# A change to a kernel

A Trainium2 kernel in raw Bass. Each change is traced through the code before it is run; then its result is given, and at the end why.

## The inputs

From the reference program:

~~~python
D_MODEL = 2048
BATCH = 1
SEQ = 256
DEPTH = 1
MIX_WIDTH = D_MODEL
RWKV_WIDTH = MIX_WIDTH // 2
RWKV_HEAD = 64
RWKV_HEADS = RWKV_WIDTH // RWKV_HEAD
DECAY_LORA = 64
AAA_LORA = 64
GATE_LORA = 160
RWKV_LN_EPS = 64e-5
ATT_WIDTH = MIX_WIDTH - RWKV_WIDTH
ATT_HEAD = 128
ATT_HEADS = ATT_WIDTH // ATT_HEAD
ATT_KV_HEADS = 2
IDX_HEADS = 16
IDX_HEAD = 64
TOPK_MAX = 256
Q_BLOCK = 128
ROPE_THETA = 500000.0
N_MEM = 256
CROSS_HEADS = 4
CROSS_HEAD = 128
D_FF = 4 * D_MODEL
NORM_EPS = 1e-5
RWKV_SPLITS = (RWKV_WIDTH, RWKV_WIDTH, RWKV_WIDTH, DECAY_LORA, AAA_LORA, GATE_LORA)
ATT_SPLITS = (ATT_WIDTH, ATT_KV_HEADS * ATT_HEAD, ATT_KV_HEADS * ATT_HEAD,
              IDX_HEADS * IDX_HEAD, IDX_HEAD, IDX_HEADS)
RWKV_COLS = sum(RWKV_SPLITS)
ATT_COLS = sum(ATT_SPLITS)
IN_COLS = RWKV_COLS + ATT_COLS
CHUNK = 64
N_META = 16
HEAD_DIM = 128
SB_HEADS = 8
FOX_HEADS = 8
SB_WIDTH = SB_HEADS * HEAD_DIM
FOX_WIDTH = FOX_HEADS * HEAD_DIM
MIX_WIDTH_2 = SB_WIDTH + FOX_WIDTH
def setup_inputs(seed=0):
    out = dict(first_inputs(seed))
    for name, value in second_inputs(seed + 1).items():
        if name != "x":
            out[name + "_2"] = value
    return out
def setup_inputs(seed=0):
    import zlib
    import numpy as np
    out = dict(_drawn_inputs(seed))
    spreads = {}
    factors = {'lnx_w': 3.428,
     'lnx_b': 3.432,
     'norm_cross': 7.908,
     'norm_mem': 5.568,
     'fox_q_gain_2': 5.643,
     'fox_k_gain_2': 6.148,
     'sb_out_gain_2': 8.11,
     'fox_out_gain_2': 13.262,
     'norm_ffn_2': 7.985}
    for name, (base, spread) in spreads.items():
        noise = np.random.default_rng([zlib.crc32(name.encode()), seed]).standard_normal(out[name].shape)
        drawn = base * np.exp(spread * noise) if base else spread * noise
        out[name] = jnp.asarray(drawn.astype(out[name].dtype))
    for name, factor in factors.items():
        out[name] = (out[name] * factor).astype(out[name].dtype)
    return out
~~~

## The kernel

This version passes the check below. Parts that the changes do not touch are left out, as marked.

~~~python
import numpy as np
import concourse.bass as bass
from concourse import mybir
from concourse.alu_op_type import AluOpType as ALU
from contextlib import ExitStack
FP32 = mybir.dt.float32
I32 = mybir.dt.int32
U32 = mybir.dt.uint32
FP32R = mybir.dt.float32r
ACT = mybir.ActivationFunctionType
AX = mybir.AxisListType.X
P = 128
D = 2048
SEQ = 256
TILES = SEQ // P
META = 16
CTX = META + SEQ
SLABS = D // P
FF = 4 * D
R_W, R_HEAD = 1024, 64
# ... lines 21 to 23 left out
A_W, A_HEAD, A_HEADS, A_KV = 1024, 128, 8, 2
I_HEADS, I_HEAD = 16, 64
# ... lines 26 to 32 left out
E_HEADS, E_TOP, N_KEYS = 8, 16, 128
# ... lines 34 to 43 left out
CHUNK = 512
SLOTS = 4
SLOT_SLABS = 2
PARTS = 4
AHEAD = 3
# ... lines 49 to 54 left out
class Product:
    def __init__(self, name, w, k, col0, widths, tok, per_body, lo=META, hi=CTX, row0=0, packed=False, near=False):
        self.name, self.w, self.k, self.col0, self.widths, self.tok = name, w, k, col0, widths, tok
        self.row0, self.slabs = row0, k // P
        self.per_body, self.bodies = per_body, len(widths) // per_body
        self.lo, self.hi, self.packed, self.near = lo, hi, packed, near
        self.tiles = k // (P * SLOT_SLABS)
        self.turns = self.tiles * per_body // SLOTS
# ... lines 63 to 68 left out
    def slab(self, i, c, n):
        return i * (self.per_body * self.slabs) + (self.slab0 + c * self.slabs + n)
# ... lines 71 to 73 left out
def lay_out(products):
    turn, slab, used = 0, 0, [0] * 8
# ... lines 76 to 80 left out
class Chain:
    def __init__(self, eng, sem):
        self.eng, self.sem, self.n = eng, sem, 0
    def __call__(self, ins):
        self.n += 1
        ins.then_inc(self.sem, 1)
        self.eng.wait_ge(self.sem, self.n)
        return self.n
def build(nc, A, out):
    with ExitStack() as ctx:
        sems = {}
        def sem(name):
            if name not in sems:
                sems[name] = ctx.enter_context(nc.semaphore(name))
            return sems[name]
        TOTAL = 53120
        X0 = 14816
        XN, RING = SLABS * CTX, SLOTS * SLOT_SLABS * CHUNK
# ... lines 99 to 104 stand in the diff
        for name, off, n in (("w_hi", RING, PARTS * CHUNK), ("w_lo", RING + PARTS * CHUNK, PARTS * CHUNK),
                             ("x_hi", X0, XN), ("x_lo", X0 + XN, XN),
                             ("hid_hi", BASE, FF * SEQ // 2 // P), ("hid_lo", BASE + FF * SEQ // 2 // P, FF * SEQ // 2 // P),
                             ("mem_hi", MEM_AT, TILES * D), ("mem_lo", MEM_AT + TILES * D, TILES * D),
                             ("logit_hi", LOGIT_AT, SLABS * HEADS2), ("logit_lo", LOGIT_AT + SLABS * HEADS2, SLABS * HEADS2), ("", TOTAL, 0)):
            if off > place:
                ctx.enter_context(nc.sbuf_tensor(f"space_{place}", [P, off - place], FP32))
            if n:
                parts[off] = ctx.enter_context(nc.sbuf_tensor(name, [P, n], FP32R))
# ... lines 114 to 117 left out
        def at(off, *shape):
            n = 1
            for s in shape:
                n *= s
            assert off + n <= TOTAL, (off, n)
            v = zone_all[:, off - BASE:off - BASE + n] if off >= BASE else lasting[:, off:off + n]
            assert off >= BASE or off + n <= BASE
            if len(shape) == 2:
                v = v.rearrange("p (a b) -> p a b", a=shape[0])
            if len(shape) == 3:
                v = v.rearrange("p (a b c) -> p a b c", a=shape[0], b=shape[1])
            return v
        def part_at(off, *shape):
            n = shape[0] * shape[1]
            return parts[off][:, 0:n].rearrange("p (a b) -> p a b", a=shape[0])
# ... lines 133 to 143 left out
        ident = take(P)
# ... lines 145 to 150 left out
        diag_at = top[0]
# ... lines 152 to 154 left out
        small = take(552)
# ... lines 156 to 158 left out
        base = top[0]
        assert base == BASE
        bank = lambda k: acc[:, k, :]
# ... lines 162 to 211 left out
        spots = [X0 + i * n4 for i in range(7)] + [x_rest + 3 * R_W + i * n4 for i in range(3)]
# ... lines 213 to 277 left out
        sq_k, sq_q = flat(merged)[:, 0:HEADS2 * CTX], flat(fgate)
        FOX_PIECES = [(flat(fkT)[:, a:min(a + CHUNK, HEADS2 * CTX)], sq_k[:, a:min(a + CHUNK, HEADS2 * CTX)], 1)
                      for a in range(0, HEADS2 * CTX, CHUNK)]
# ... lines 281 to 283 left out
        fox_root = spare[:, 0:4 * CHUNK].rearrange("p (k c) -> p k c", k=4)
        piece_bank = lambda i: (7, 4, 5, 6)[i % 4]
# ... lines 286 to 325 stand in the diff
            Product("in0", w("w_in"), D, 0, [CHUNK] * 2, True, 2),
            Product("cross_k", w("w_kv_cross"), D, 0, [CHUNK], False, 1, 0, SEQ),
# ... lines 328 to 344 left out
            Product("query", w("peer_w_query_2"), D, 0, [CHUNK] * 4, False, 4),
        ):
# ... lines 347 to 352 stand in the diff
        acc_free = [sem(f"acc_free{i}") for i in range(8)]
        def chunk_done(eng, g, c, i=0):
            eng.wait_ge(slab_used, g.slab(i, c, g.slabs - 1) + PARTS + 1)
# ... lines 356 to 410 left out
        def loop(eng, n, body, first=0):
            if n == first + 1:
                body(first)
            elif n > first:
                with eng.Fori(first, n) as i:
                    body(i)
# ... lines 417 to 424 left out
        s_yr0, s_lnx, s_yv, s_ysd, s_yr, s_out = (sem(n) for n in (
# ... lines 426 to 434 left out
        def places(first, second, n, ahead):
            a, b = G[first], G[second]
            if n < 2 * a.slabs + ahead:
                return first, divmod(n, a.slabs)
            return second, divmod(n - 2 * a.slabs, b.slabs)
        def hooks(first, second, calls, ahead=0):
            found = {first: {}, second: {}}
            for n, f in sorted(calls, key=lambda e: e[0]):
                name, key = places(first, second, n, ahead)
                before = found[name].get(key)
                found[name][key] = f if before is None else (lambda f=f, before=before: (before(), f()))
# ... lines 446 to 465 stand in the diff
        def _(sp):
            def load_params():
                chunk_done(sp, G["cross_v"], 0)
                sp.dma_start(w0, A["w_decay0"][0].partition_broadcast(P)).then_inc(s_par, 16)
                for n, name in enumerate(("a0", "k_k", "k_a")):
                    sp.dma_start(params[:, n], A[name][0].partition_broadcast(P)).then_inc(s_par, 16)
            def stream(g):
                rows = g.w.rearrange("(s p) n -> p s n", p=P)
                def body(i):
                    for c in range(g.per_body):
# ... lines 476 to 478 left out
                        for j in range(g.tiles):
                            slot = g.tile(i, c, j)[0]
                            if g.slab0 or c or j >= SLOTS:
                                sp.wait_ge(lo_ready, g.slab(i, c, SLOT_SLABS * (j + 1 - SLOTS)))
                            cols = bass.ds(i * (g.per_body * CHUNK) + g.col0 + c * CHUNK, width)
                            r0 = g.row0 // P + SLOT_SLABS * j
                            sp.dma_start(ring[:, slot, :, 0:width], rows[:, r0:r0 + SLOT_SLABS, cols]
                                         ).then_inc(tile_full[slot], 16)
                loop(sp, g.bodies, body)
            for t in range(TILES):
                sp.dma_start(h[:, t], A["x"][0, t * P:(t + 1) * P, :]).then_inc(s_x, 16)
            sp.wait_ge(s_rows0, 1)
            for row, rows, name in GAIN_ROWS:
                sp.dma_start(gain_rows[row:row + rows], A[name][0].rearrange("(s p) -> s p", p=P)).then_inc(s_gain, 16)
            sp.dma_start(gain_rows[BIAS_ROW:BIAS_ROW + 1, 0:HEADS2], A["b_forget_2"]).then_inc(s_gain, 16)
            for g in G.values():
                stream(g)
# ... lines 496 to 506 stand in the diff
            step = Chain(pool, s_pool)
            def keep(m, pattern, base, cm, cmp=ALU.is_ge, fill=0.0):
                return step(pool.affine_select(out=m, in_=m, pattern=pattern, base=base,
# ... lines 510 to 514 left out
            def rests(*names, after={}):
                for name in names:
                    g = G[name]
                    def body(i):
                        for c in range(g.per_body):
                            width = g.widths[c]
                            for s in range(g.slabs):
                                slot, k = g.tile(i, c, s // SLOT_SLABS)[0], s % PARTS
                                pool.wait_ge(hi_ready, g.slab(i, c, s) + 1)
                                pool.tensor_tensor(w_lo[:, k, 0:width], ring[:, slot, s % SLOT_SLABS, 0:width],
                                                   w_hi[:, k, 0:width].bitcast(FP32), ALU.subtract).then_inc(lo_ready, 1)
                                if (c, s) in after:
                                    after[c, s]()
                    loop(pool, g.bodies, body)
# ... lines 529 to 610 left out
            pool.wait_ge(lo_ready, G["mix"].slab(0, 0, 0))
            rests("mix", "cross_q", "cross_o", "up0", "down0", "up1", "down1")
            for k in range(8):
                pool.wait_ge(acc_free[k], G["fox_kv"].used0[k] + 1)
            pool.dma_start(w_logit, A["w_in_2"][0].rearrange("(s p) n -> p s n", p=P)[:, :, 7 * W2:C_IN]).then_inc(s_meta, 16)
            step(pool.memset(pick[0:HEADS2], 0.0))
            keep(pick[0:HEADS2], [[-1, HEADS2], [0, P]], 0, 1, ALU.not_equal, 1.0)
            pool.memset(ones, 1.0).then_inc(s_c2, 1)
            pool.wait_ge(s_meta, 16)
# ... lines 620 to 652 stand in the diff
            def norm_start(name, src, rows=P, xn=xn):
                act.activation(xn[0:rows, 0], src(0), ACT.Square, accum_out=ssum[0:rows, 0:1]).then_inc(s_ss, 1)
            def norm_finish(name, src, rows=P, xn=xn):
# ... lines 656 to 659 left out
                act.activation(xn[0:rows, 0], src(0), ACT.Copy, scale=var[0:rows, 0:1]).then_inc(s_xn, 1)
# ... lines 661 to 663 left out
            def hi(g, i, c, s, width=None):
                width = width or g.widths[min(c, len(g.widths) - 1)]
                slot, turn = g.tile(i, c, s // SLOT_SLABS)
# ... lines 667 to 670 left out
            def round_and_read(g, read=lambda i, c: None, before_last=None, between={}, rounded=AHEAD, at_first={}):
# ... lines 672 to 693 left out
                last_hooks, done = (between, AHEAD) if g.bodies > 1 else ({**at_first, **between}, rounded)
# ... lines 695 to 1027 left out
            def square_heads(t, kind):
                act.wait_ge(a_done, (M_FOX if kind else M_SB) + (t + 1) * HEADS2)
                junk = spare[:, t * W2:(t + 1) * W2] if kind else fgate[:, t]
                act.activation(junk, merged[:, t, kind * W2:(kind + 1) * W2], ACT.Square,
                               accum_out=ssum[:, t:t + 1]).then_inc(s_ss, 1)
# ... lines 1033 to 1035 left out
            def round_fox(c, t):
# ... lines 1037 to 1039 left out
                for j in range(4):
                    last = act.activation(foxT[0][:, 4 * c + j, t * P:(t + 1) * P], src[:, j], ACT.Copy,
                                          scale=gains[:, 5, 8 + 4 * c + j:8 + 4 * c + j + 1])
# ... lines 1043 to 1068 left out
            def read_subkeys():
                for k in range(4):
                    act.wait_ge(s_sk, k + 1)
                    act.activation(subkT[:, 4 * k:4 * k + 4], bank(4 + k).rearrange("p (j c) -> p j c", j=4), ACT.Copy).then_inc(s_skT, 1)
            round_and_read(G["out2_sb"], between={(2, 5): read_subkeys})
            first_hooks = quick_norm("ffn", G["query"], xn3, 6, xn3[:, 0, 0:CHUNK])
            def read_scores(c):
                act.wait_ge(s_sp, c + 1)
                b = 4 * (c % 2)
                act.activation(scores[:, :, c * CHUNK:(c + 1) * CHUNK], acc[:, b:b + TILES], ACT.Copy).then_inc(s_sc, 1)
            round_and_read(G["query"], reader_T("query", (pqT, pqT[:, 8:16]), SEQ),
                           between={(c + 1, 12): lambda c=c: read_scores(c) for c in range(3)}, rounded=4, at_first=first_hooks)
            read_scores(3)
            def exp_gates(hx):
# ... lines 1083 to 1104 stand in the diff
            TT, TS, STT, RED = dve.tensor_tensor, dve.tensor_scalar, dve.scalar_tensor_tensor, dve.tensor_reduce
            def norm_scale(name, eps, rows=P, width=D, src=None, xn=xn, normed=None):
                tiles = norm_tiles[name]
                if src:
                    dve.drain()
                    dve.tensor_tensor_reduce(out=xn[:, 1], in0=src(1), in1=src(1), scale=1.0, scalar=0.0, op0=ALU.mult,
                                             op1=ALU.add, accum_out=ssum[:, 1:2]).then_inc(s_ss, 1)
                dve.wait_ge(s_ss, sums0[name] + tiles)
                TS(var[0:rows, 0:tiles], ssum[0:rows, 0:tiles], 1.0 / width, eps, ALU.mult, ALU.add).then_inc(s_var, 1)
# ... lines 1114 to 1118 left out
            def rest_turned(name, dst, gain, rows=P, tiles=TILES, slabs=SLABS, off=META, slab0=0):
                for t in range(tiles):
                    for k in range(slabs // 4):
# ... lines 1122 to 1124 left out
                        cols = slice(off + t * P, off + t * P + rows)
                        hi, lo = (x[:, 4 * k:4 * k + 4, cols] for x in dst)
# ... lines 1127 to 1552 left out
            def gate_heads(c, t):
                cols = slice(c * CHUNK, (c + 1) * CHUNK)
# ... lines 1555 to 1558 left out
            def rest_fox(c, t):
                dve.wait_ge(s_xh, g0["fox"] + 2 * c + t + 1)
                src = fox_bank(c, t).rearrange("p (s c) -> p s c", s=4)
                hi, lo = (x[:, 4 * c:4 * c + 4, t * P:(t + 1) * P] for x in foxT)
# ... lines 1563 to 1566 left out
            def add_chunk(g, c):
                chunk_done(dve, g, c)
                for t in range(TILES):
                    k = 2 * (c % 2) + t
                    cols = h[:, t, c * CHUNK:(c + 1) * CHUNK]
# ... lines 1572 to 1596 left out
            dve.wait_ge(s_erow, 32)
            dve.wait_ge(s_xn, xn0["ffn"] + 4)
            dve.wait_ge(s_xd, xd0["ffn"] + 4)
            for t in range(TILES):
                TT(hb[:, t], xn3[:, t], gain_row, ALU.mult).then_inc(s_hb, 1)
            b1 = best1.bitcast(FP32)
            i1 = bestf.bitcast(U32)
            jn = picked[:, 0].bitcast(U32)
            hi, lo = picked[:, 1].bitcast(U32), picked[:, 2].bitcast(U32)
# ... lines 1606 to 1611 stand in the diff
                w = work1[:, 0:src.shape[-1]]
                step(dve.match_replace(w, val[:, 0:8], src, TAKEN))
                step(dve.max(val[:, 8:16], w))
                step(dve.max_index(idx[:, 8:16], val[:, 8:16], w))
            cw = lambda t: coef[:, t].rearrange("p (h k) -> p h k", h=E_HEADS)
            pair = best1.rearrange("p (h q) a -> p h q a", q=2)
            lists = bestf.rearrange("p (h q) a -> p h q a", q=2)
            def choose(t, c):
                hs, ks, js = slice(2 * c, 2 * c + 2), slice(4 * c, 4 * c + 4), slice(2 * c * E_TOP, 2 * (c + 1) * E_TOP)
                shape = [P, 2, E_TOP, E_TOP]
                rows = hot[:, js]
                cand = rows.rearrange("p (h a) b -> p h a b", h=2)
                flat = rows.rearrange("p a b -> p (a b)")
                for k in range(4 * c, 4 * c + 4):
                    best16(best1[:, k], i1[:, k], scores[:, t, k * N_KEYS:(k + 1) * N_KEYS])
                step(TT(cand, pair[:, hs, 0].unsqueeze(3).to_broadcast(shape), pair[:, hs, 1].unsqueeze(2).to_broadcast(shape), ALU.add))
                for e in range(2):
                    j = (2 * c + e) * E_TOP
                    best16(best2[:, t, 2 * c + e], jn[:, j:j + E_TOP], flat[:, e * 256:(e + 1) * 256])
                ins = TT(cw(t)[:, hs], best2[:, t, hs], best2[:, t, hs, 0:1].to_broadcast([P, 2, E_TOP]), ALU.subtract)
                if c % 2:
                    ins.then_inc(s_bs, 1)
                TS(hi[:, js], jn[:, js], 4, None, ALU.logical_shift_right)
                TS(lo[:, js], jn[:, js], 15, None, ALU.bitwise_and)
                step(dve.tensor_copy(bestf[:, ks], i1[:, ks]))
                step(dve.tensor_copy(picked[:, 1:3, js], picked[:, 1:3, js].bitcast(U32)))
                for q_ in range(2):
                    at_ = picked[:, 1 + q_, js].rearrange("p (h k) -> p h k", h=2).unsqueeze(3).to_broadcast(shape)
# ... lines 1640 to 1659 stand in the diff
                step(RED(esum[:, t, hs], cw(t)[:, hs], AX, ALU.add))
                step(dve.reciprocal(esum[:, t, hs], esum[:, t, hs]))
# ... lines 1662 to 1705 stand in the diff
                pe.sem_inc(acc_free[k], 1)
            pe.sem_inc(slab_used, PARTS)
# ... lines 1708 to 2164 left out
            def turn_fox(c, t):
# ... lines 2166 to 2172 left out
                for j in range(4):
                    first = W2 + (4 * c + j) * P
# ... lines 2175 to 2208 left out
            def key_scores(c):
                for k in range(4 * (c % 2), 4 * (c % 2) + 4):
                    pe.wait_ge(acc_free[k], g.used0[k] + c // 2 + 2)
                for t in range(TILES):
                    for j in range(4):
                        last = pe.matmul(bank(4 * (c % 2) + t)[:, j * P:(j + 1) * P], pqT[:, 4 * c + j, t * P:(t + 1) * P],
                                         subkT[:, 4 * c + j], start=True, stop=True)
                last.then_inc(s_sp, 1)
            before = {(c + 1, 8): lambda c=c: key_scores(c) for c in range(3)}
            for c in (2, 3):
                before[c, 0] = lambda c=c: pe.wait_ge(s_sc, c - 1)
            product(g, xT, before, first_hooks)
            key_scores(3)
# ... lines 2222 to 2239 stand in the diff
    nc = bacc.Bacc("TRN2", target_bir_lowering=False, num_devices=1)
    arrays, dram = {}, {}
# ... lines 2242 to 2249 left out
~~~

## The check

Each version is built for the chip and then run in the instruction-level simulator with its race detector on. The run must end, and the outputs must be finite and agree with the reference within bounds. A version can fail by a data race, a semaphore race, a deadlock, NaN or inf, wrong values, a read of memory that it has not written, or a refusal by the build. The simulator fills memory that was never written with NaN and refuses most reads of bytes that still belong to an earlier tile. The race detector takes semaphore waits and drains, with what follows from them, as order. Queue order serves between TensorE's matmuls and transposes, except in the row-tile case below; on another engine it does not order a compute instruction's write after an earlier compute instruction's read, whatever the distance. It also counts as data races, when nothing orders them, two engines on one PSUM bank and 32-partition quadrant, reads included; two matmuls from different row tiles of one tiling mode into one bank and quadrant; and two Pool instructions in which different Q7 cores both read or both write the same 16 partitions, the cores being counted from each operand's start partition. A wait on an engine's compute instruction covers its earlier compute instructions. Most reads of SBUF or PSUM bytes last written under another tensor's name are refused, padding included.

## Change 1, to the kernel above

~~~diff
--- before.py
+++ after.py
@@ -99,6 +99,8 @@
         BASE = X0 + 2 * XN
         MEM_AT = BASE + TILES * IN_COLS + 2 * C_HEADS * SEQ + TILES * D
         with nc.sbuf_tensor("lasting", [P, BASE], FP32) as lasting, nc.sbuf_tensor("zone", [P, TOTAL - BASE], FP32) as zone_all:
+            pass
+        with nc.sbuf_tensor("before_dense", [P, X0 + 1024], FP32), nc.sbuf_tensor("dense", [P, TILES * P * N_KEYS], FP32) as dense_all:
             pass
         LOGIT_AT = BASE + 26688
         parts, place = {}, 0
@@ -286,40 +288,71 @@
         fox_turned = parts[BASE + FF * SEQ // 2 // P]
         fox_bank = lambda c, t: bank(3 if (c, t) == (1, 1) else 7)
         foxT = tuple(fox_turned[:, n * 8 * SEQ:(n + 1) * 8 * SEQ].rearrange("p (s c) -> p s c", s=8) for n in range(2))
+        C_AT, HALF_D = X0 + 1024, D // 2
         z = base
-        hb = at(z, TILES, D); z += TILES * D
+        pqT = at(z, 2 * E_HEADS, SEQ); z += 2 * E_HEADS * SEQ
         gain_row = at(z, D); z += D
-        pqT = at(z, 2 * E_HEADS, SEQ); z += 2 * E_HEADS * SEQ
         subk = at(z, 2 * E_HEADS, P); z += 2 * E_HEADS * P
+        z = C_AT + TILES * P * N_KEYS // 2
         subkT = at(z, 2 * E_HEADS, P); z += 2 * E_HEADS * P
-        xn3 = at(z, TILES, D); z += TILES * D
-        scores = at(z, TILES, 2 * E_HEADS * N_KEYS); z += TILES * 2 * E_HEADS * N_KEYS
-        bufs_z = z
-        best1 = at(z, 2 * E_HEADS, E_TOP); z += 2 * E_HEADS * E_TOP
+        free_row_at = z
+        z = C_AT + TILES * P * N_KEYS - 2 * TILES * D - 3472
+        best1 = at(z, 2 * E_HEADS, E_TOP)
+        split_keys = at(z, 2 * TILES, P)
+        z += 2 * E_HEADS * E_TOP
         bestf = at(z, 2 * E_HEADS, E_TOP); z += 2 * E_HEADS * E_TOP
         work1 = at(z, 256); z += 256
         best2 = at(z, TILES, E_HEADS, E_TOP); z += TILES * E_HEADS * E_TOP
         hot = at(z, E_HEADS * E_TOP, E_TOP); z += E_HEADS * E_TOP * E_TOP
         picked = at(z, 3, E_HEADS * E_TOP); z += 3 * E_HEADS * E_TOP
         iota16 = at(z, E_TOP); z += E_TOP
-        experts = at(z, TILES, P).bitcast(U32); z += TILES * P
+        assert free_row_at + D <= z - 3472
+        scores_at = z
+        scores = at(z, TILES, 2 * E_HEADS * N_KEYS); z += TILES * 2 * E_HEADS * N_KEYS
+        hb_at = z
+        hb = at(z, TILES, D); z += TILES * D
+        assert z == C_AT + TILES * P * N_KEYS
+        half_rows_at = z
+        xn3 = at(z, TILES, D); z += TILES * D
         dots = at(z, TILES, P); z += TILES * P
-        coef = at(z, TILES, P); z += TILES * P
         esum = at(z, TILES, E_HEADS); z += TILES * E_HEADS
         assert z <= TOTAL, z
-        spots = [base + n * D for n in (2, 5, 7, 8)] + [z] + [n * D for n in range(4)] + [X0 + n * D for n in range(4)]
-        spots += [base + n * D for n in (3, 4, 6)]
-        assert z + D <= TOTAL
-        rows_buf = [at(spot, D) for spot in spots]
+        z = diag_at - 8 - 5 * P
+        experts = at(z, TILES, P).bitcast(U32); z += TILES * P
+        coef = at(z, TILES, P); z += TILES * P
+        key_no = at(z, P); z += P
+        z = diag_at
+        diag = at(z, 4, P); z += 4 * P
+        half_rows_no = at(z, TILES, P).bitcast(U32); z += TILES * P
+        coefT = at(z, TILES, P); z += TILES * P
+        assert z <= diag_at + 2 * TILES * CTX
+        keysT = small[:, 40:552].rearrange("p (k s) -> p k s", k=2 * TILES)
         junk = hot.rearrange("p a b -> p (a b)")
-        diag = at(diag_at, 4, 2, P)
-        PAIRS_OF_ROWS, HALF_ROWS = 8, P // 2
-        ROUNDS = HALF_ROWS // (2 * PAIRS_OF_ROWS)
-        EXPERT_PHASES = [(hx, table) for hx in range(2 * TILES) for table in ("peer_u_2", "peer_v_2")]
+        U_SPOTS = [base + 4096, base + 6144, half_rows_at, half_rows_at + D, free_row_at] + [n * D for n in range(4)]
+        U_SPOTS += [X0 + n * D for n in range(4)] + [C_AT + TILES * P * N_KEYS // 2, base, base + D]
+        U_SPOTS += [scores_at, scores_at + D, hb_at]
+        u_rows = [at(spot, D) for spot in U_SPOTS]
+        FIRST_TILE, SECOND_TILE = (5, 7, 8, 13, 4, 6, 0, 1, 9, 10, 11, 12, 14, 15), (5, 7, 8, 13, 4, 16, 17, 18)
+        U_SLOTS = TILES * P
+        U_BUF = [q if q < 16 else FIRST_TILE[(q - 16) % 14] if q < P else SECOND_TILE[(q - P) % 8] for q in range(U_SLOTS)]
+        U_SEM = [b if b < 16 else b - 7 for b in U_BUF]
+        U_USE = [U_SEM[:q].count(U_SEM[q]) for q in range(U_SLOTS)]
+        U_BEFORE = [max([k for k in range(q) if U_SEM[k] == U_SEM[q]], default=None) for q in range(U_SLOTS)]
+        half_rows = [at(half_rows_at + n * HALF_D, HALF_D) for n in range(4)]
+        V_EARLY = 96
+        V_AFTER = {80 + k: k for k in range(64)} | {150 + 2 * k: 64 + k for k in range(V_EARLY - 64)}
+        CHOOSE_AFTER = {40: (0, 2), 64: (0, 3), 88: (1, 0), 104: (1, 1), 118: (1, 2), 126: (1, 3)}
+        COEFS_AFTER = {66: 0, 129: 1, 220: 2, 255: 3}
+        HALF_ROWS = P // 2
         half_slice = lambda hx: slice(hx % 2 * HALF_ROWS, (hx % 2 + 1) * HALF_ROWS)
-        row_of = lambda hx, i, n, k: hx % 2 * HALF_ROWS + i * 2 * PAIRS_OF_ROWS + 2 * n + k
-        dots_round, sums_round = (lambda hx, i: 2 * hx * ROUNDS + i), (lambda hx, i: (2 * hx + 1) * ROUNDS + i)
-        BY_PE, BY_DVE = range(0, PAIRS_OF_ROWS, 2), range(1, PAIRS_OF_ROWS, 2)
+        dense = dense_all.rearrange("p (t i) -> p t i", i=N_KEYS)
+        GROUPS = TILES * P // 4
+        one_hot = at(D, 2, 2 * 4 * P)
+        hot_of = lambda g, k: one_hot[:, g % 2, k * 4 * P:(k + 1) * 4 * P].rearrange("p (n c) -> p n c", n=4)
+        v_raw = at(0, 4, HALF_D)
+        v_hi, v_lo = (part_at(RING + n * PARTS * CHUNK, 2, HALF_D) for n in range(2))
+        dense_now = parts[X0][:, 0:1024].rearrange("p (k s t) -> p k s t", k=2, s=2)
+        BY_DVE = 768
         G = {}
         w = lambda n: A[n][0]
         for g in (
@@ -347,6 +380,7 @@
             G[g.name] = g
         lay_out(list(G.values()))
         following = dict(zip(list(G)[:-1], list(G)[1:]))
+        TURNS = sum(g.turns * g.bodies for g in G.values())
         tile_full = [sem(f"tile_full{i}") for i in range(SLOTS)]
         hi_ready, lo_ready = sem("hi_ready"), sem("lo_ready")
         slab_used = sem("slab_used")
@@ -446,20 +480,26 @@
             return found[first], found[second]
         step_at = lambda k: 3 * k + 1
         s_ang, s_trig, s_rope, s_kturn, s_kT2 = (sem(n) for n in ("angle_ready", "sines_ready", "rotated", "keys_turned", "keyT_ready"))
-        s_qturn, s_qT2, s_ix, s_rel, s_acc2, s_sel = (sem(n) for n in (
-            "queries_turned", "queryT_ready", "index_product", "relu_ready", "index_added", "selected"))
+        s_qturn, s_qT2, s_ix, s_rel, s_acc2 = (sem(n) for n in (
+            "queries_turned", "queryT_ready", "index_product", "relu_ready", "index_added"))
         s_meta, s_c2, s_vt, s_vr, s_lg, s_lf0, s_lf1, s_lf2, s_ct, s_cc = (sem(n) for n in (
             "meta_loaded", "const2_ready", "values_turned", "values_read", "logits_done", "logits_biased", "logits_log",
             "cum_ready", "cum_turned", "cum_column"))
         s_lw = sem("logit_weights_split")
-        s_fs, s_fp, s_fr, s_fn, s_l, s_fg, s_mg, s_erow = (sem(n) for n in (
-            "fox_squares", "fox_sums", "fox_roots", "fox_normed", "stick_log", "gate2_exp", "merged_ready", "expert_rows_loaded"))
-        s_sk, s_skT, s_sp, s_sc, s_bs, s_be, s_ix0, s_dot, s_gelu, s_coef, s_hb = (sem(n) for n in (
+        s_fs, s_fp, s_fr, s_fn, s_l, s_mg, s_erow = (sem(n) for n in (
+            "fox_squares", "fox_sums", "fox_roots", "fox_normed", "stick_log", "merged_ready", "expert_rows_loaded"))
+        s_sk, s_skT, s_sp, s_sc, s_bs, s_be, s_ix0, s_dot, s_gelu, s_hb = (sem(n) for n in (
             "subkeys_turned", "subkeysT_ready", "key_scores_done", "key_scores_read", "best_shifted", "best_exp",
-            "experts_ready", "dots_ready", "gelu_done", "coef_ready", "hb_ready"))
+            "experts_ready", "dots_ready", "gelu_done", "hb_ready"))
         s_diag, s_coefs = sem("diagonals_ready"), sem("coefs_ready")
-        rows_full = [sem(f"rows_full{n}") for n in range(PAIRS_OF_ROWS)]
-        rows_used = [sem(f"rows_used{n}") for n in range(PAIRS_OF_ROWS)]
+        u_full = [sem(f"u_row_full{n}") for n in range(16)]
+        v_full = [sem(f"half_row_full{n}") for n in range(4)]
+        s_dotted, s_wpe, s_wdve = sem("u_row_dotted"), sem("half_row_weighed_pe"), sem("half_row_weighed_dve")
+        s_keys, s_keysT, s_keysR, s_coefT, s_coefR = (sem(n) for n in (
+            "keys_split", "key_columns_turned", "key_columns_ready", "coef_turned", "coef_columns_ready"))
+        s_hot, s_dense, s_denseR = sem("one_hots_ready"), sem("dense_product"), sem("dense_read")
+        s_vlo_dve = sem("v_low_ready_dve")
+        V_SLAB = G["query"].slab(0, 3, SLABS - 1) + 1
         s_hm, s_hid, s_fin, s_fgain = sem("meta_rows_loaded"), sem("hidden_ready"), sem("final_norm"), sem("final_gain_loaded")
         block = ctx.enter_context(nc.Block())
         @block.sync
@@ -496,11 +536,22 @@
                 if g.name == "in":
                     sp.wait_ge(s_gd, TILES)
                     sp.dma_start(bonus_row, A["r_k"][0].rearrange("h n -> (h n)").partition_broadcast(P)).then_inc(s_par, 16)
-            for t in range(TILES):
-                for c in range(4):
-                    cols = slice(c * CHUNK, (c + 1) * CHUNK)
-                    sp.wait_ge(s_hb, TILES + 4 * t + c + 1)
-                    sp.dma_start(out[0, t * P:(t + 1) * P, cols], h[:, t, cols]).then_inc(s_out, 16)
+            for i in range(N_KEYS):
+                if i == 0:
+                    sp.wait_ge(s_dot, 2 * TILES)
+                if i == 2:
+                    sp.wait_ge(s_dense, GROUPS)
+                if i >= 4:
+                    sp.wait_ge(s_vlo_dve, i - 3)
+                    sp.wait_ge(lo_ready, V_SLAB + i - 3)
+                sp.dma_start(v_raw[:, i % 4], A["peer_v_2"][0][i * P:(i + 1) * P, 0:HALF_D]).then_inc(tile_full[i % 4], 16)
+            for n, (t, c) in enumerate([(1, 2), (1, 3), (0, 2), (0, 3), (0, 0), (0, 1), (1, 0), (1, 1)]):
+                cols = slice(c * CHUNK, (c + 1) * CHUNK)
+                if n < 2:
+                    sp.wait_ge(s_wdve, U_SLOTS - V_EARLY)
+                else:
+                    sp.wait_ge(s_hb, TILES + n - 1)
+                sp.dma_start(out[0, t * P:(t + 1) * P, cols], h[:, t, cols]).then_inc(s_out, 16)
             sp.wait_ge(s_out, 16 * 4 * TILES)
         @block.gpsimd
         def _(pool):
@@ -620,33 +671,53 @@
             step(pool.tensor_copy(logit_w[0], w_logit))
             TT(logit_w[1], w_logit, logit_w[0].bitcast(FP32), ALU.subtract).then_inc(s_lw, 1)
             rests("fox_kv", "fox_q", "sb_k", "sb_q", "sb_v", "fox_gate", "out2_fox", "out2_sb")
-            def gather(phase, i, n, k):
-                (hx, table), rnd = EXPERT_PHASES[phase], phase * ROUNDS + i
-                if n == 0 and k == 0 and i % 2 == 0:
-                    pool.wait_ge(s_ix0, 2 * hx + i // 2 + 1)
-                if k == 0 and rnd:
-                    pool.wait_ge(rows_used[n], rnd)
-                j = row_of(hx, i, n, k)
+            def gather_u(q):
+                t, j, b = q // P, q % P, U_BUF[q]
+                if j % 32 == 0:
+                    pool.wait_ge(s_ix0, q // 32 + 1)
+                if U_USE[q]:
+                    pool.wait_ge(s_dotted, U_BEFORE[q] + 1)
+                if b in (16, 17):
+                    pool.wait_ge(s_ix0, 4 * TILES)
+                elif b == 18:
+                    pool.wait_ge(s_dot, 2)
                 pool.indirect_dma_start(
-                    out=rows_buf[2 * n + k], out_offset=None, in_=A[table][0],
-                    in_offset=bass.IndirectOffsetOnAxis(ap=experts[:, hx // 2, j:j + 1], axis=0)
-                ).then_inc(rows_full[n], 16)
-            early = [(0, 0), (0, 1), (1, 0), (1, 1), (2, 0)]
-            rests("query", after={at_: lambda n=n, k=k: gather(0, 0, n, k) for at_, (n, k) in zip(((2, 15), (3, 2), (3, 5), (3, 8), (3, 11)), early)})
+                    out=u_rows[b], out_offset=None, in_=A["peer_u_2"][0],
+                    in_offset=bass.IndirectOffsetOnAxis(ap=experts[:, t, j:j + 1], axis=0)
+                ).then_inc(u_full[U_SEM[q]], 16)
+            v_halves = A["peer_v_2"][0].rearrange("e (c d) -> (e c) d", c=2)
+            def gather_v(q):
+                t, j, b = q // P, q % P, q % 4
+                if q >= V_EARLY + 4:
+                    pool.wait_ge(s_wdve, q - 4 - V_EARLY + 1)
+                elif q >= 4:
+                    pool.wait_ge(s_wpe, q - 4 + 1)
+                else:
+                    pool.wait_ge(s_dotted, 4)
+                pool.indirect_dma_start(
+                    out=half_rows[b], out_offset=None, in_=v_halves,
+                    in_offset=bass.IndirectOffsetOnAxis(ap=half_rows_no[:, t, j:j + 1], axis=0)
+                ).then_inc(v_full[b], 16)
+            early = ((2, 15), (3, 2), (3, 5), (3, 8), (3, 11))
+            rests("query", after={at_: lambda q=q: gather_u(q) for q, at_ in enumerate(early)})
             pool.wait_ge(lo_ready, G["query"].slab(0, 3, SLABS - 1) + 1)
-            gather(0, 0, 2, 1)
-            gather(0, 0, 3, 0)
+            gather_u(5)
+            gather_u(6)
             chunk_done(pool, G["query"], 3)
-            gather(0, 0, 3, 1)
-            for phase in range(len(EXPERT_PHASES)):
-                for i in range(ROUNDS):
-                    for n in range(PAIRS_OF_ROWS):
-                        if phase == 0 and i == 0 and n < 4:
-                            continue
-                        if phase == 0 and i == 0 and n == 6:
-                            pool.wait_ge(s_sp, 4)
-                        for k in range(2):
-                            gather(phase, i, n, k)
+            for q in range(7, U_SLOTS):
+                if q == 13:
+                    pool.wait_ge(s_sp, 4)
+                gather_u(q)
+                if q in V_AFTER:
+                    gather_v(V_AFTER[q])
+            done = V_EARLY
+            for i in range(N_KEYS):
+                while done < min(U_SLOTS, V_EARLY + 4 + (i * (U_SLOTS - V_EARLY - 4)) // (N_KEYS - 4)):
+                    gather_v(done)
+                    done += 1
+                pool.wait_ge(hi_ready, V_SLAB + i + 1)
+                pool.tensor_tensor(v_lo[:, i % 2, BY_DVE:], v_raw[:, i % 4, BY_DVE:], v_hi[:, i % 2, BY_DVE:].bitcast(FP32),
+                                   ALU.subtract).then_inc(lo_ready, 1)
         @block.scalar
         def _(act):
             step = Chain(act, s_act)
@@ -1083,22 +1154,69 @@
                 act.wait_ge(s_bs, hx + 1)
                 part = coef[:, hx // 2, half_slice(hx)]
                 act.activation(part, part, ACT.Exp).then_inc(s_be, 1)
-            exp_gates(0)
-            for hx in range(2 * TILES):
+            def gelu_dots(hx):
                 act.wait_ge(s_dot, hx + 1)
                 part = dots[:, hx // 2, half_slice(hx)]
                 act.activation(part, part, ACT.Gelu).then_inc(s_gelu, 1)
-                act.wait_ge(s_coefs, hx + 1)
-                for i in range(ROUNDS):
-                    for n in BY_PE:
-                        if i:
-                            act.wait_ge(rows_used[n], sums_round(hx, i))
-                        for k in range(2):
-                            slot = row_of(hx, i, n, k)
-                            last = act.activation(diag[:, n // 2, k], ident, ACT.Copy, scale=coef[:, hx // 2, slot:slot + 1])
-                        last.then_inc(s_diag, 1)
-                    if i == 2 and hx + 1 < 2 * TILES:
-                        exp_gates(hx + 1)
+            def diagonal(q):
+                if q >= 4:
+                    act.wait_ge(s_wpe, q - 4 + 1)
+                act.activation(diag[:, q % 4], ident, ACT.Copy, scale=coef[:, 0, q:q + 1]).then_inc(s_diag, 1)
+            def one_hots(g):
+                if g >= 2:
+                    act.wait_ge(s_dense, g - 1)
+                for n in range(4):
+                    s_ = 4 * g + n
+                    for k in range(2):
+                        last = act.activation(hot_of(g, k)[:, n], key_no, ACT.Abs, scale=-1.0, bias=keysT[:, k, s_:s_ + 1])
+                step(last)
+                step(act.activation(one_hot[:, g % 2], one_hot[:, g % 2], ACT.Relu, scale=-1.0, bias=1.0))
+                for n in range(4):
+                    s_ = 4 * g + n
+                    last = act.activation(hot_of(g, 1)[:, n], hot_of(g, 1)[:, n], ACT.Copy, scale=coefT[:, 0, s_:s_ + 1])
+                last.then_inc(s_hot, 1)
+            def read_dense(g):
+                act.wait_ge(s_dense, g + 1)
+                act.activation(dense[:, 4 * g:4 * g + 4], bank(6 + g % 2).rearrange("p (n c) -> p n c", n=4), ACT.Copy).then_inc(s_denseR, 1)
+            def read_coefs(t):
+                act.wait_ge(s_coefT, t + 1)
+                act.activation(coefT[:, t], bank(7)[:, 0:P], ACT.Copy).then_inc(s_coefR, 1)
+                act.wait_ge(s_coefR, t + 1)
+            exp_gates(0)
+            gelu_dots(0)
+            exp_gates(1)
+            act.wait_ge(s_coefs, 1)
+            for q in range(48):
+                diagonal(q)
+            exp_gates(2)
+            exp_gates(3)
+            gelu_dots(1)
+            for q in range(48, 64):
+                diagonal(q)
+            act.wait_ge(s_keysT, 1)
+            act.activation(keysT.rearrange("p k s -> p (k s)"), bank(6), ACT.Copy).then_inc(s_keysR, 1)
+            act.wait_ge(s_coefs, 2)
+            act.wait_ge(s_keysR, 1)
+            read_coefs(0)
+            for g in range(GROUPS // TILES):
+                one_hots(g)
+                if g:
+                    read_dense(g - 1)
+                if 64 + g < V_EARLY:
+                    diagonal(64 + g)
+            read_dense(GROUPS // TILES - 1)
+            gelu_dots(2)
+            gelu_dots(3)
+            read_coefs(1)
+            for g in range(GROUPS // TILES, GROUPS):
+                read_dense(g)
+            act.wait_ge(s_denseR, GROUPS)
+            for i in range(N_KEYS):
+                act.wait_ge(tile_full[i % 4], 16 * (TURNS + i // 4 + 1))
+                if i >= 2:
+                    act.wait_ge(slab_used, PARTS + V_SLAB + i - 1)
+                act.activation(v_hi[:, i % 2], v_raw[:, i % 4], ACT.Copy)
+                act.activation(dense_now[:, 0, i % 2], dense[:, :, i], ACT.Copy).then_inc(hi_ready, 1)
         @block.vector
         def _(dve):
             step = Chain(dve, s_vec)
@@ -1606,6 +1724,8 @@
             step(dve.memset(iota16[:, 0:1], 0.0))
             for k in range(1, E_TOP):
                 step(dve.memset(iota16[:, k:k + 1], float(k)))
+            step(dve.memset(work1[:, 0:P], 1.0))
+            step(dve.tensor_tensor_scan(key_no, work1[:, 0:P], work1[:, 0:P], -1.0, ALU.add, ALU.bypass))
             def best16(val, idx, src):
                 step(dve.max(val[:, 0:8], src))
                 step(dve.max_index(idx[:, 0:8], val[:, 0:8], src))
@@ -1640,20 +1760,22 @@
                     step(TT(cand, at_, iota16.unsqueeze(1).unsqueeze(1).to_broadcast(shape), ALU.is_equal))
                     step(TT(cand, cand, lists[:, hs, q_].unsqueeze(2).to_broadcast(shape), ALU.mult))
                     step(RED(picked[:, 1 + q_, js], rows, AX, ALU.add))
+                step(TS(picked[:, 0, js], picked[:, 2, js], 2.0, 1.0, ALU.mult, ALU.add))
+                STT(half_rows_no[:, t, js], picked[:, 1, js], 2.0 * N_KEYS, picked[:, 0, js], ALU.mult, ALU.add)
                 STT(experts[:, t, js], picked[:, 1, js], float(N_KEYS), picked[:, 2, js], ALU.mult, ALU.add).then_inc(s_ix0, 1)
                 dve.wait_ge(s_ix0, 4 * t + c + 1)
-            def dot_products(hx):
-                t = hx // 2
-                for i in range(ROUNDS):
-                    for n in range(PAIRS_OF_ROWS):
-                        dve.wait_ge(rows_full[n], (dots_round(hx, i) + 1) * 32)
-                        for k in range(2):
-                            slot = row_of(hx, i, n, k)
-                            last = dve.tensor_tensor_reduce(out=junk, in0=rows_buf[2 * n + k], in1=hb[:, t], scale=1.0, scalar=0.0,
-                                                            op0=ALU.mult, op1=ALU.add, accum_out=dots[:, t, slot:slot + 1])
-                            if k == 1:
-                                last.then_inc(rows_used[n], 1)
-                            dve.drain()
+            def split_experts():
+                for t in range(TILES):
+                    TS(hi, experts[:, t], 7, None, ALU.logical_shift_right)
+                    step(TS(lo, experts[:, t], N_KEYS - 1, None, ALU.bitwise_and))
+                    step(dve.tensor_copy(split_keys[:, 2 * t:2 * t + 2], picked[:, 1:3].bitcast(U32)))
+                dve.nop().then_inc(s_keys, 1)
+            def dot_product(q):
+                t, j, b = q // P, q % P, U_BUF[q]
+                dve.wait_ge(u_full[U_SEM[q]], 16 * (U_USE[q] + 1))
+                dve.tensor_tensor_reduce(out=junk, in0=u_rows[b], in1=hb[:, t], scale=1.0, scalar=0.0,
+                                         op0=ALU.mult, op1=ALU.add, accum_out=dots[:, t, j:j + 1]).then_inc(s_dotted, 1)
+                dve.drain()
             def gates(hx):
                 t, hs = hx // 2, slice(4 * (hx % 2), 4 * (hx % 2) + 4)
                 dve.wait_ge(s_be, hx + 1)
@@ -1662,44 +1784,62 @@
                 step(TT(cw(t)[:, hs], cw(t)[:, hs], esum[:, t, hs].unsqueeze(2).to_broadcast([P, 4, E_TOP]), ALU.mult))
             def coefs(hx):
                 t, part = hx // 2, half_slice(hx)
-                dve.nop().then_inc(s_dot, 1)
                 gates(hx)
                 dve.wait_ge(s_gelu, hx + 1)
                 step(TT(coef[:, t, part], coef[:, t, part], dots[:, t, part], ALU.mult))
                 dve.nop().then_inc(s_coefs, 1)
-            def weigh_rows(hx, i):
-                t = hx // 2
-                for n in BY_DVE:
-                    dve.wait_ge(rows_full[n], (sums_round(hx, i) + 1) * 32)
-                    for k in range(2):
-                        slot = row_of(hx, i, n, k)
-                        last = STT(h[:, t], rows_buf[2 * n + k], coef[:, t, slot:slot + 1], h[:, t], ALU.mult, ALU.add)
-                        if k == 1:
-                            last.then_inc(rows_used[n], 1)
-                        dve.drain()
-            def add_sums(t):
-                for n in BY_PE:
-                    dve.wait_ge(rows_used[n], sums_round(2 * t + 1, ROUNDS - 1) + 1)
-                for c in range(4):
-                    cols = h[:, t, c * CHUNK:(c + 1) * CHUNK]
-                    TT(cols, bank(4 * t + c), cols, ALU.add).then_inc(s_hb, 1)
+            def one_hots(g):
+                dve.wait_ge(s_dense, g - 1)
+                for n in range(4):
+                    s_ = 4 * (g - GROUPS // TILES) + n
+                    TS(hot_of(g, 0)[:, n], key_no, keysT[:, 2, s_:s_ + 1], None, ALU.is_equal)
+                    last = TS(hot_of(g, 1)[:, n], key_no, keysT[:, 3, s_:s_ + 1], coefT[:, 1, s_:s_ + 1], ALU.is_equal, ALU.mult)
+                last.then_inc(s_hot, 1)
+            def weigh_half_row(q):
+                t, j, b = q // P, q % P, q % 4
+                dve.wait_ge(v_full[b], 16 * (q // 4 + 1))
+                STT(h[:, t, HALF_D:], half_rows[b], coef[:, t, j:j + 1], h[:, t, HALF_D:], ALU.mult, ALU.add).then_inc(s_wdve, 1)
+                dve.drain()
+            def add_bank(t, c, b):
+                cols = h[:, t, c * CHUNK:(c + 1) * CHUNK]
+                TT(cols, bank(b), cols, ALU.add).then_inc(s_hb, 1)
             for c in range(2):
                 dve.wait_ge(s_sc, c + 1)
                 choose(0, c)
             dve.wait_ge(lo_ready, G["query"].slab(0, 3, SLABS - 1) + 1)
-            for hx in range(2 * TILES):
-                dot_products(hx)
-                coefs(hx)
-                for i in range(ROUNDS):
-                    weigh_rows(hx, i)
-                    if i < 2 and hx + 1 < 2 * TILES:
-                        t, c = (hx + 1) // 2, (hx + 1) % 2 * 2 + i
-                        if t == 0:
-                            dve.wait_ge(s_sc, c + 1)
-                        choose(t, c)
-                    if i == 2 and hx == 2:
-                        add_sums(0)
-            add_sums(1)
+            for q in range(U_SLOTS):
+                dot_product(q)
+                if q % HALF_ROWS == HALF_ROWS - 1:
+                    dve.nop().then_inc(s_dot, 1)
+                if q in CHOOSE_AFTER:
+                    t, c = CHOOSE_AFTER[q]
+                    if t == 0:
+                        dve.wait_ge(s_sc, c + 1)
+                    choose(t, c)
+                    if (t, c) == (1, 3):
+                        split_experts()
+                if q in COEFS_AFTER:
+                    coefs(COEFS_AFTER[q])
+            dve.wait_ge(s_keysR, 1)
+            dve.wait_ge(s_coefR, 2)
+            for g in range(GROUPS // TILES, GROUPS):
+                one_hots(g)
+            done = V_EARLY
+            for i in range(N_KEYS):
+                dve.wait_ge(hi_ready, V_SLAB + i + 1)
+                TT(v_lo[:, i % 2, 0:BY_DVE], v_raw[:, i % 4, 0:BY_DVE], v_hi[:, i % 2, 0:BY_DVE].bitcast(FP32), ALU.subtract)
+                TT(dense_now[:, 1, i % 2], dense[:, :, i], dense_now[:, 0, i % 2].bitcast(FP32), ALU.subtract).then_inc(s_vlo_dve, 1)
+                while done < V_EARLY + ((i + 1) * (U_SLOTS - V_EARLY)) // N_KEYS:
+                    weigh_half_row(done)
+                    done += 1
+            dve.wait_ge(s_diag, V_EARLY)
+            dve.wait_ge(s_wpe, V_EARLY)
+            for c in range(2):
+                add_bank(0, 2 + c, 4 + c)
+            dve.wait_ge(slab_used, PARTS + V_SLAB + N_KEYS)
+            for t in range(TILES):
+                for c in range(2):
+                    add_bank(t, c, 2 * t + c)
         @block.tensor
         def _(pe):
             for k in range(8):
@@ -2222,18 +2362,52 @@
             for k in range(8):
                 pe.wait_ge(acc_free[k], G["query"].used0[k] + G["query"].uses(k) + 1)
             pe.wait_ge(s_sc, 4)
-            for hx in range(2 * TILES):
-                t = hx // 2
-                for i in range(ROUNDS):
-                    for n in BY_PE:
-                        pe.wait_ge(s_diag, (hx * ROUNDS + i) * len(BY_PE) + n // 2 + 1)
-                        pe.wait_ge(rows_full[n], (sums_round(hx, i) + 1) * 32)
-                        for k in range(2):
-                            for c in range(4):
-                                last = pe.matmul(bank(4 * t + c), diag[:, n // 2, k], rows_buf[2 * n + k][:, c * CHUNK:(c + 1) * CHUNK],
-                                                 start=hx % 2 == 0 and i == 0 and n == 0 and k == 0,
-                                                 stop=hx % 2 == 1 and i == ROUNDS - 1 and n == 6 and k == 1)
-                        last.then_inc(rows_used[n], 1)
+            def weigh_half_row(q):
+                pe.wait_ge(s_diag, q + 1)
+                pe.wait_ge(v_full[q % 4], 16 * (q // 4 + 1))
+                for c in range(2):
+                    last = pe.matmul(bank(4 + c), diag[:, q % 4], half_rows[q % 4][:, c * CHUNK:(c + 1) * CHUNK],
+                                     start=q == 0, stop=q == V_EARLY - 1)
+                last.then_inc(s_wpe, 1)
+            def turn_coefs(t):
+                pe.wait_ge(s_coefs, 2 * t + 2)
+                if t:
+                    pe.wait_ge(s_denseR, GROUPS // TILES)
+                pe.transpose(bank(7)[:, 0:P], coef[:, t], ident).then_inc(s_coefT, 1)
+            def dense_group(g):
+                pe.wait_ge(s_hot, g + 1)
+                if g >= 2:
+                    pe.wait_ge(s_denseR, g - 1)
+                for n in range(4):
+                    last = pe.matmul(bank(6 + g % 2)[:, n * P:(n + 1) * P], hot_of(g, 1)[:, n], hot_of(g, 0)[:, n], start=True, stop=True)
+                last.then_inc(s_dense, 1)
+            for q in range(64):
+                weigh_half_row(q)
+            pe.wait_ge(s_keys, 1)
+            for k in range(2 * TILES):
+                last = pe.transpose(bank(6)[:, k * P:(k + 1) * P], split_keys[:, k], ident)
+            last.then_inc(s_keysT, 1)
+            turn_coefs(0)
+            for g in range(GROUPS // TILES):
+                dense_group(g)
+                if 64 + g < V_EARLY:
+                    weigh_half_row(64 + g)
+            turn_coefs(1)
+            for g in range(GROUPS // TILES, GROUPS):
+                dense_group(g)
+            def v_tiles(i, first=False, final=False):
+                for k in range(2):
+                    pe.wait_ge(s_vlo_dve, i * 2 + k + 1)
+                    pe.wait_ge(lo_ready, V_SLAB + i * 2 + k + 1)
+                    for n, (cp, vp) in enumerate(((0, v_hi), (1, v_hi), (0, v_lo))):
+                        for t in range(TILES):
+                            for c in range(2):
+                                last = pe.matmul(bank(2 * t + c), dense_now[:, cp, k, t * P:(t + 1) * P], vp[:, k, c * CHUNK:(c + 1) * CHUNK],
+                                                 start=first and k == 0 and n == 0, stop=final and k == 1 and n == 2)
+                    last.then_inc(slab_used, 1)
+            v_tiles(0, first=True)
+            loop(pe, N_KEYS // 2 - 1, v_tiles, 1)
+            v_tiles(N_KEYS // 2 - 1, final=True)
 def kernel(**inputs):
     import concourse.bacc as bacc
     from concourse.bass_utils import run_bass_kernel_spmd
~~~

### Trace

**Step 1. The hunks in order.**
- Hunk 1 adds `before_dense` and `dense`, which alias the freed `lasting`/`zone` space.
- Hunk 2 moves `pqT`, `subk`, `subkT`, `scores`, `hb`, `xn3`, `experts` and `coef`. It adds 19 u-row spots, half rows, `one_hot`, `v_raw`, `v_hi/v_lo`, `dense_now` and schedule tables.
- Hunk 3 adds `TURNS`.
- Hunk 4 swaps semaphores; `s_sel`, `s_fg`, `s_coef` and the row pairs go.
- SP streams 128 v tiles and reorders the output stores.
- Pool gathers u rows and odd v half rows, then computes part of `v_lo`.
- ACT makes diagonals, first-tile one-hots, dense reads and `v_hi`.
- DVE gains `key_no`, `half_rows_no`, key splitting, second-tile one-hots and half-row sums.
- PE uses banks 4/5 for half rows, 6/7 for dense and turns, 0 to 3 for the dense product.

**Step 2. Addresses.** BASE = 14816 + 2·16·272 = 23520 and C_AT = 15840. `dense` covers 15840..48608, split at 32224. `pqT` is 23520..27616, `gain_row` ..29664, `subk` ..31712, `subkT` 32224..34272, the free row ..36320. `best1` starts at 36944, `hot` is 37968..40016, `scores` 40416..44512, `hb` 44512..48608. `xn3`/half rows are 48608..52704; `esum` ends at 52976, under 53120 words. The total is unchanged. Diagonal space is 512+256+256 = 1024 ≤ 1088. Asserts hold. `before_dense` is X0+1024 = C_AT wide, so the alias lands right.

**Step 3. Do moved buffers meet older users?** `subkT` overlaps `foxT` (31712..35808). `read_subkeys` waits `s_sk` from PE inside `out2_sb`, issued after the `out2_fox` matmuls, so those reads are covered if `out2_fox` comes first, as Pool's order shows. `experts`, `coef` and `key_no` sit below `diag_at`, and `half_rows_no` inside it, written during the query product. The owners at lines 145-154, and the wait before loading `subk`, are left out; this stays unseen.

**Step 4. U gathers.** q=0 overwrites `gain_row`: `s_ix0 >= 1` follows the `hb` products on DVE. q=5,6 land in the ring after the last `lo_ready`; 7,8 on `w_hi/w_lo` after `chunk_done`; 13 to 15 on `subkT`/`pqT` after `s_sp` 4. Buffers 16,17 cover `scores`, with `s_ix0 >= 8`, after `choose(1,3)`. Buffer 18 covers `hb[:,0]`, with `s_dot >= 2`; tile 1 reads `hb[:,1]`, untouched. Shared semaphores (16 to 18 map to 9 to 11) have `U_BEFORE` waits, so no two DMAs in flight share a count.

**Step 5. Index arithmetic.** `picked[0] = 2·lo+1`, then 256·hi + that = 2·expert+1: the second half under `(e c) d`, at most 32767, exact. The chained `TS` is stepped, and `s_ix0`'s wait covers both STTs. `key_no` scans from −1 by adding one: 0..127. `split_keys` overlays `best1/bestf` only after the last `choose`.

**Step 6. Could the first tile's schedule deadlock?** `coefs(0)` after q=66 needs `s_be` 1 and `s_gelu` 1, both available by then. Pool at u 84 issues v 4, waiting `s_wpe` 1, which needs diagonal 0 and v 0, issued at u 80. ACT stops at 48 diagonals and awaits `s_bs` 4 (q=126) and `s_dot` 2 (q=127). Pool at u 127 issues v 47, needing `s_wpe` 44: met. DVE at 129 awaits `s_gelu` 2, which ACT gives next. Pool reaches v 52 at u 132, needing diagonal 48, after that gelu. No cycle.

**Step 7. Middle stretch.** PE alternates `dense_group(g)` and row 64+g. ACT's `diagonal(64)` follows `one_hots(0)` and needs `s_wpe` 61. PE group 2 needs `s_denseR` 1, given after `one_hots(1)`, which has no wait beyond step. v 95 is issued at u 212, before DVE blocks at 220 on `s_gelu` 3; that gelu follows `read_dense(31)`, reachable from those rows. Then `s_dot` 4 and `coefs(3)` complete.

**Step 8. Are live bytes overwritten by dense?** First-half writes end at 32224. Second-tile buffers are 0..2048, 4096..8192, 32224..36320 and 40416..46560: all outside it. `one_hot` is 2048..4096, only buffer 6, absent from `SECOND_TILE`. Second-half writes follow `s_dot` 4, so `hot` as `junk`, `hb` and rows are finished. Every later dense read is of bytes written under `dense`.

**Step 9. Banks 6 and 7.** ACT reads keys from 6 and coefs from 7 before `s_hot` 1. `turn_coefs(1)` waits `s_denseR` 32. Group 33 writes bank 7 only after DVE's `s_coefR >= 2`. `s_hot` changes incrementer at 33; DVE waits on an ACT instruction later than ACT's 32nd increment, so the count is ordered. The PSUM collision rule in the Trainium skill's PSUM page is met through these waits. Banks 4 and 5 accumulate alone.

**Step 10. Dense operands.** `keysT[:,k,s]` has slots on partitions, so the product is [low, high] for token s, and `dense[:,:,i]` pairs with v rows 128i..128i+127. ACT's relu(1−|key−k|) is exact on integers, with steps between. DVE's two pointer scalars are both FP32.

**Step 11. V loop.** SP i=0,1 fill 0..2048 after `s_dot` 4; i=2,3 fill the one-hot bytes after `s_dense` 64. Slot reuse at i=4 needs `s_vlo_dve` 1 and `lo_ready` V_SLAB+1, and DVE itself waited for ACT. ACT i=2 waits `slab_used` PARTS+V_SLAB+1: tile 0 consumed, and PE awaited both low parts. PE runs 0, Fori 1..62, 63: 128 slabs. `tile_full` starts at 16·TURNS per slot.

**Step 12. Pool against DVE late.** Pool at i gathers to 100+floor(156i/124); DVE after i has weighed floor(1.25(i+1)). At i=31 Pool awaits 39; DVE has 38 after iteration 30 and reaches 40 in 31. Iteration 31 needs tile 29 consumed, whose Pool part is done, and rows through 135, while Pool has issued 136. At i=124 Pool awaits 156, which DVE gives in iteration 124. No cycle.

**Step 13. Ending.** Stores of (1,2),(1,3) wait `s_wdve` 160; tile 1's second half is wholly DVE's. Six `add_bank` calls take `s_hb` from 2 to 8, in the stores' order. Eight stores give 128 on `s_out`. Each `h` update is drained, meeting the Trainium skill's VectorE warning about same-engine read-after-write.

**Step 14. Weighing.** No printed line leads to a fault. The riskiest access is `dense` written over retired rows; `gelu_dots(3)` on ACT before `read_dense(32)` closes the second half, and `s_coefs` 2 the first. What remains is unseen: owners of bytes near `diag_at`, any left-out use of removed semaphores, and the semaphore total, up by about 13. The forecast is a pass.

Verdict before the run: it passes the check (chance of passing: 72 in 100).

### Result

The version passed the check. It also gave the right result on a Trainium2 chip.

## Why change 1 passed

A near version failed with a semaphore race:

~~~text
SemaphoreRace: SP (I-1862) waits for semaphore $217 hb_ready >= 3, which can be met by DVE (I-16914) (incremented it to 3) and also by DVE (I-16916) (incremented it to 5): on hardware the wait may pass after either.
~~~

From that version to this one:

~~~diff
--- before.py
+++ after.py
@@ -546,7 +546,10 @@
                     sp.wait_ge(lo_ready, V_SLAB + i - 3)
                 sp.dma_start(v_raw[:, i % 4], A["peer_v_2"][0][i * P:(i + 1) * P, 0:HALF_D]).then_inc(tile_full[i % 4], 16)
-            for n, (t, c) in enumerate([(t, c) for half in (2, 0) for t in range(TILES) for c in (half, half + 1)]):
+            for n, (t, c) in enumerate([(1, 2), (1, 3), (0, 2), (0, 3), (0, 0), (0, 1), (1, 0), (1, 1)]):
                 cols = slice(c * CHUNK, (c + 1) * CHUNK)
-                sp.wait_ge(s_hb, TILES + n + 1)
+                if n < 2:
+                    sp.wait_ge(s_wdve, U_SLOTS - V_EARLY)
+                else:
+                    sp.wait_ge(s_hb, TILES + n - 1)
                 sp.dma_start(out[0, t * P:(t + 1) * P, cols], h[:, t, cols]).then_inc(s_out, 16)
             sp.wait_ge(s_out, 16 * 4 * TILES)
@@ -1834,6 +1837,4 @@
             for c in range(2):
                 add_bank(0, 2 + c, 4 + c)
-            for c in range(2):
-                dve.nop().then_inc(s_hb, 1)
             dve.wait_ge(slab_used, PARTS + V_SLAB + N_KEYS)
             for t in range(TILES):
~~~

The weakest place is the final stores, which read `h` on the count `s_hb`. In the near version SP's first store waited `s_hb >= 3`. DVE issued the two `add_bank(0, 2 + c, 4 + c)` adds, then two `dve.nop().then_inc(s_hb, 1)`. The message says value 3 could come from I-16914 or from I-16916, which incremented it to 5. With `s_hb` at 2 from the `hb` products, the adds make it 3 and 4 and the nops 5 and 6, so these are the first add and the first nop, two instructions later.

The deciding rule is in the Trainium skill's PSUM page: a nop runs on the sequencer, which waits only for earlier instructions to be dispatched, so its increment is no completion signal. The nop could supply the 3 while the adds were still running.

This version removes both nops. Stores of (1,2) and (1,3) wait `s_wdve, U_SLOTS - V_EARLY` = 160, an increment carried by each half-row STT. The other six wait `s_hb` 3 to 8, each supplied by an `add_bank` TT in the order (0,2), (0,3), (0,0), (0,1), (1,0), (1,1), which the store list matches.

The surviving nops on `s_dot`, `s_keys` and `s_coefs` each follow `dve.drain()` or a stepped wait, so no unfinished work precedes them.

The trace in hindsight. The forecast was right. Step 13 decided it: 160 on `s_wdve`, `s_hb` from 2 to 8, and matching store order. It did not ask which kind of instruction carries each increment, and the trace never examined the remaining `dve.nop().then_inc` lines, so the central risk closed only in part.

This statement of step 13 is false: "Each `h` update is drained". Only `weigh_half_row` ends with `dve.drain()`; the six `add_bank` adds have none, and SP is held by their own increments.

Step 14's "up by about 13" recounts as 32 added less 19 removed, 13. Step 3 left the owners near `diag_at` to unseen lines; step 14 left the semaphore total and uses of removed names. The pass settles those for this build.

To carry over. When a semaphore counts finished engine work and a nop is added to fill its count, check that a drain or a wait on that work stands before the nop, or that the nop is ordered after every wait that does not count it; otherwise let the producing instruction carry the increment, or wait on another semaphore that it carries.
